# A change to a kernel

A Trainium2 kernel in Tile. Each change is traced through the code before it is run; then its result is given, and at the end why.

## The inputs

From the reference program:

~~~python
D_MODEL = 1024
BATCH = 1
SEQ = 128
DEPTH = 2
DEC_BATCH = 1
DEC_SEQ = 1024
PAST_LEN = 128
GRID_W = 64
BRANCH_W = 512
N_BRANCH = 3
SSM_P = 16
SSM_G = BRANCH_W // SSM_P
SSM_N = 64
N_DIR = 2
FOURIER_GROUPS = 4
FOURIER_C = BRANCH_W // FOURIER_GROUPS
HEAD_DIM = 64
N_HEADS = BRANCH_W // HEAD_DIM
N_KV = 2
KV_GROUP = N_HEADS // N_KV
KV_W = N_KV * HEAD_DIM
Q_BLOCK = 128
ROPE_THETA = 10000.0
EPS = 1e-6
DT_MIN = 1e-3
DT_MAX = 1e-1
SPLITS = (BRANCH_W, 2 * BRANCH_W, 3 * BRANCH_W, 4 * BRANCH_W, 5 * BRANCH_W,
          5 * BRANCH_W + KV_W, 5 * BRANCH_W + 2 * KV_W)
IN_WIDTH = 6 * BRANCH_W + 2 * KV_W
kernel_name = 'hybrid_s5_fnet_gqa_diffusion_step'
~~~

The reference program's inputs, by name, type and shape:

~~~text
x_prompt: float32 [1, 128, 1024]
x_sample: float32 [1, 1024, 1024]
cache_k: float32 [1, 2, 128, 2, 64]
cache_v: float32 [1, 2, 128, 2, 64]
state_ssm: float32 [1, 2, 2, 32, 64, 2]
c: float32 [1, 1024]
c_ctx: float32 [1024]
norm_g: float32 [2, 1024]
ada_w: float32 [2, 1024, 3072]
ada_b: float32 [2, 3072]
w_in: float32 [2, 1024, 3328]
ssm_a_re: float32 [2, 2, 32, 64]
ssm_a_im: float32 [2, 2, 32, 64]
ssm_log_dt: float32 [2, 2, 32]
ssm_b_re: float32 [2, 2, 32, 64, 16]
ssm_b_im: float32 [2, 2, 32, 64, 16]
ssm_c_re: float32 [2, 2, 32, 16, 64]
ssm_c_im: float32 [2, 2, 32, 16, 64]
ssm_d: float32 [2, 512]
glu_w: float32 [2, 512, 1024]
fnet_w: float32 [2, 512, 512]
q_gain: float32 [2, 64]
k_gain: float32 [2, 64]
w_branch: float32 [2, 3, 512, 1024]
merge_w: float32 [2, 1024, 3072]
merge_b: float32 [2, 3072]
w_out: float32 [2, 1024, 1024]
final_g: float32 [1024]
~~~

## The kernel

This version passes the check below. Parts that the changes do not touch are left out, as marked.

~~~python
import math
from contextlib import ExitStack, contextmanager
import numpy as np
import concourse.bass as bass
import concourse.tile as tile
from concourse import mybir
F = mybir.dt.float32
R = mybir.dt.float32r
AF = mybir.ActivationFunctionType
OP = mybir.AluOpType
AX = mybir.AxisListType
PSUM = bass.MemoryType.PSUM
DRAM = bass.MemoryType.DRAM
D = 1024
DEPTH = 2
SP = 128
SL = 1024
NT = SP + SL
BW = 512
KD = D // 128
# ... lines 21 to 25 left out
EPS = 1e-6
TS = [(0, 384), (384, 384), (768, 384)]
# ... lines 28 to 41 left out
    tp = np.array([8 * c + s for s in range(8) for c in range(16)])
# ... lines 43 to 45 left out
    half = np.concatenate([8 * c + 1, 8 * c + 2, 8 * c + 3, 8 * np.arange(64), 8 * np.arange(64) + 4])
    angl = 2 * np.pi * ((half[:, None] * half[None, :]) % 1024) / 1024
    sc = 1.0 / math.sqrt(1024 * 128)
# ... lines 49 to 54 left out
    col = np.tile(np.arange(64), SL // 64).astype(np.float32)
# ... lines 56 to 68 left out
def drive(*gens):
    live = [[0.0, g, float(t)] for g, t in gens]
    while live:
        e = min(live, key=lambda x: x[0])
        try:
            e[0] += (next(e[1]) or 1.0) / e[2]
        except StopIteration:
            live.remove(e)
class Program:
    def __init__(self, ctx, tc, I, O, dbg=None):
        self.ctx, self.tc, self.nc, self.I, self.O, self.dbg = ctx, tc, tc.nc, I, O, dbg or {}
# ... lines 80 to 85 stand in the diff
        return self.sb("jo", [128, 384], bufs=3)
    def jt(self, src):
# ... lines 88 to 90 left out
    def pst(self, tag, shape=(128, 512), dtype=F):
        return self.ps.tile(list(shape), dtype, name=tag, tag=tag, bufs={"pd": 2, "pt": 2, "pv": 1, "pa": 1}[tag])
    def dma(self, out, in_):
        if in_.dtype == R:
            out, in_ = out.bitcast(F), in_.bitcast(F)
        return self.nc.sync.dma_start(out, in_)
# ... lines 97 to 100 left out
    def act(self, out, in_, func=AF.Copy, bias=None, scale=None, accum=None):
        kw = {}
        if bias is not None:
            kw["bias"] = bias
        if scale is not None:
            kw["scale"] = scale
        if accum is not None:
            kw["accum_out"] = accum
        return self.nc.scalar.activation(out, in_, func, **kw)
    def tt(self, out, a, b, op, e=None):
        return (e or self.nc.vector).tensor_tensor(out=out, in0=a, in1=b, op=op)
# ... lines 112 to 115 left out
        return self.tt(out, a, hi.bitcast(F), OP.subtract, e=self.nc.gpsimd)
    def split_sb(self, hi, lo, src):
        self.act(hi, src)
        self.sub_pool(lo, src, hi)
# ... lines 120 to 126 left out
    def mm(self, out, w, x, first=True, last=True, **kw):
        return self.nc.tensor.matmul(out, w, x, start=first, stop=last, **kw)
    def tr(self, out, in_, ident=None):
        i = self.ident if ident is None else ident
        n = in_.shape[0]
        return self.nc.tensor.transpose(out, in_, i[:n, :n])
    def setup(self):
        nc, I = self.nc, self.I
        self.ident = self.sb("ident", [128, 128])
        self.dma(self.ident, I["ident"])
        self.identr = self.sb("identr", [128, 128], R)
# ... lines 138 to 192 stand in the diff
        self.dma(st[:, :nk], ap.rearrange("(k p) n -> p k n", p=128))
        return st, nk
    def wsplit(self, st, nk):
# ... lines 196 to 201 left out
        self.blocks, self.units, self.uload, self.usplit, self.upos = [], [], {}, {}, 0
        self.nl = self.nsplit = 0
    def dense_add(self, blocks):
        for b in blocks:
            b["u"] = []
            for ap in b["w"]:
                b["u"].append(len(self.units))
                self.units.append(ap)
            self.blocks.append(b)
# ... lines 211 to 217 left out
    def dense(self, n):
        for _ in range(n):
            b = self.blocks.pop(0)
            u0 = b["u"][0]
# ... lines 222 to 228 stand in the diff
                    if k % 4 == 0:
                        self.dense_ahead(u)
                    hi, lo = self.usplit[u]
                    self.mm3(ps[:, :w], (hi[:, k % 4], lo[:, k % 4]), b["rhs"](k, j), k == 0, k == nk - 1)
# ... lines 233 to 269 stand in the diff
                for b in range(4):
                    self.mm(pc[:, 2 * b:2 * b + 2], row[:, 128 * b:128 * b + 128], self.sel)
                s = slice(4 * o, 4 * o + 4)
                pcv = pc[:, :8].rearrange("p (m c) -> p m c", c=2)
                self.tt(mod[:, s], pcv, self.fv["ada_b", l][:, s][:, :, None].to_broadcast([128, 4, 2]), OP.add)
                if o in (2, 3):
# ... lines 276 to 291 stand in the diff
                    kk = 4 * h + k
                    self.tr(ps[:, 128 * k:128 * k + 128], xt[:, 128 * kk:128 * kk + 128])
                dst = xT[:, 4 * h:4 * h + 4, 128 * t:128 * t + 128]
                src = ps.rearrange("p (k n) -> p k n", k=4)
# ... lines 296 to 300 left out
    def ssq_alloc(self):
        return [self.sb(f"ssq{j}", [128, 384], pool=self.np_) for j in range(3)]
    def ssq_add(self, acc, j, k, x):
        if k == 0:
            self.act(acc[j], x, AF.Square)
        else:
# ... lines 307 to 345 stand in the diff
    def colblk(self, w, c0, b, nk=8):
        return [w[512 * u:512 * u + 512, c0 + 128 * b:c0 + 128 * b + 128] for u in range(nk // 4)]
    def dma_rows(self, d, b, j, t, store):
        r = slice(128 * b, 128 * b + 128)
        if not isinstance(d, tuple):
            parts = [(d[r, 384 * j:384 * j + 384], t)]
        elif j == 0:
            parts = [(d[0][r], t[:, 0:128]), (d[1][r, 0:256], t[:, 128:384])]
# ... lines 354 to 367 left out
        nc, I, P = self.nc, self.I, self.gp
        V = nc.vector
        S = {}
        def small(n, shape=(128, 32), tmp=True):
            return self.sb("sst_" + n if tmp else "ss_" + n, list(shape), pool=P if tmp else self.ep if n == "EB" else self.sp)
        lam = {}
        for nm in ("re", "im"):
# ... lines 375 to 381 left out
        st = self.sb("ss_st", [32, 2, 64, 2], pool=P)
# ... lines 383 to 394 left out
        th, mag, kk, sn, sh = small("th"), small("mag"), small("kk"), small("sn"), small("sh")
# ... lines 396 to 408 left out
        self.act(sh, th, AF.Sin, scale=0.5)
# ... lines 410 to 421 left out
        t1, t2 = small("t1", (128, 4, 32)), small("t2", (128, 4, 32))
# ... lines 423 to 438 left out
        pT = pw.rearrange("p r k g -> p r g k")
# ... lines 440 to 462 left out
        for nm in ("re", "im"):
# ... lines 464 to 476 left out
        for nm, sgn in (("re", 1.0), ("im", -1.0)):
# ... lines 478 to 492 left out
        U = self.sb("ssU", [128, 8, 145], bufs=2, pool=self.gp)
# ... lines 494 to 498 left out
    def outer(self, a, b, c, d, g0, tag):
        e4 = lambda x: x[:, g0:g0 + 4][:, :, None, :].to_broadcast([128, 4, 16, 8])
        f4 = lambda x: x[:, g0:g0 + 4, :, None].to_broadcast([128, 4, 16, 8])
# ... lines 502 to 508 stand in the diff
        self.H = H = self.sb("A1", [128, 2, 32, 146], F)
        nc.gpsimd.memset(H[:, :, :, 0:1], 0.0)
        Us = {0: self.u_load(a_d, 0)}
        Br, Bi = S["B"][:, :, 0], S["B"][:, :, 1]
        Er, Ei = S["EB"][:, 0], S["EB"][:, 1]
        for i in range(8):
# ... lines 515 to 522 left out
            for r, x in ((0, xr), (1, xi)):
# ... lines 524 to 527 left out
                yield 4 * 109
# ... lines 529 to 535 stand in the diff
                self.act(H[0:64, :, g, 1:146], pr[0:64])
# ... lines 537 to 541 left out
    def scan_gen(self, l):
        S, H = self.S, self.H
        for k in range(128):
            n = 2 if k < 16 else 1
            if n == 2:
                cur, nxt = H[:, :, :, k:k + 18:17], H[:, :, :, k + 1:k + 19:17]
                AR = S["AR"][:, :, :, None].to_broadcast([128, 2, 32, 2])
                AI = S["AI"][:, :, :, None].to_broadcast([128, 2, 32, 2])
            else:
                cur, nxt = H[:, :, :, k + 17:k + 18], H[:, :, :, k + 18:k + 19]
                AR, AI = S["AR"][:, :, :, None], S["AI"][:, :, :, None]
            t1 = self.sb("ss_s1", [128, 2, 32, 2], bufs=2, pool=self.gp)
            t2 = self.sb("ss_s2", [128, 2, 32, 2], bufs=2, pool=self.gp)
            t1, t2 = t1[:, :, :, :n], t2[:, :, :, :n]
            self.tt(t1, AR, cur, OP.mult)
# ... lines 557 to 563 stand in the diff
        H = self.H
        fin = self.sb("ss_fin", [128, 2, 32], pool=self.gp)
        self.act(fin, H[:, :, :, 16])
        o = self.sb("qk_sq", [32, 2, 64, 2], pool=self.gp)
# ... lines 568 to 572 left out
    def ssm_out_gen(self, l, a_d, y_d):
# ... lines 574 to 579 left out
        ca, tp = {}, {}
        U = {}
        def prep(i):
# ... lines 583 to 600 left out
            KV = self.sb("ss_KV", [128, 240], bufs=2, pool=self.gp)
# ... lines 602 to 611 left out
        U[0] = self.u_load(a_d, 0)
        prep(0)
        yield 8 * 100
        for i in range(8):
# ... lines 616 to 621 left out
            if i % 2 == 0:
# ... lines 623 to 637 stand in the diff
                self.dma(y_d[0][r].rearrange("(g p) (t c) -> (p t) g c", p=16, t=8), Y[:, :, 0:16])
                self.dma(y_d[1][r].rearrange("(g p) (t c) -> (p t) g c", p=16, t=8), Y[:, :, 17:145])
    def qkv_tables(self, l):
        nc, I, P = self.nc, self.I, self.gp
# ... lines 642 to 656 left out
    def qkv_gen(self, l, qs_d, k_d, v_d, halves):
        nc, I, P = self.nc, self.I, self.gp
        w = I["w_in"][l]
        g, CG, SG = self.qkt
        for half in halves:
            c0 = C_Q + 384 * (1 - half)
            W = [[self.sb(f"qkW{u}{p}", [128, 4, 384], R, pool=P) for p in range(2)] for u in range(2)]
# ... lines 664 to 684 stand in the diff
                if half == 0:
# ... lines 686 to 693 left out
                for ty, h0, h1 in types:
# ... lines 695 to 699 left out
                    self.tt(q3[:, h0:h1], x3[:, h0:h1], CG[:, ty, s][:, None, :].to_broadcast([128, m, 64]), OP.mult)
# ... lines 701 to 707 stand in the diff
                self.sub_pool(qt[:, :nq, 1], q3[:, :nq], qt[:, :nq, 0])
                if half == 0:
                    if t == 0:
                        nk_ = self.O[2][0, l].rearrange("(c s) k e -> s c (k e)", s=8)
                        nv_ = self.O[3][0, l].rearrange("(c s) k e -> s c (k e)", s=8)
                        for s in range(8):
                            self.dma(nk_[s], qr[16 * s:16 * s + 16, 128:256])
# ... lines 715 to 732 stand in the diff
                    for k in range(8):
                        hs = (self.hh[j][:, k, o:o + 128], self.hl[j][:, k, o:o + 128])
                        self.mm3(ps[:, :384], hs, (W[k // 4][0][:, k % 4], W[k // 4][1][:, k % 4]), k == 0, k == 7)
# ... lines 736 to 746 stand in the diff
        self.dma(kc[:, 128:256], self.I["cache_k"][0, l].rearrange("t k e -> t (k e)"))
# ... lines 748 to 754 stand in the diff
        v3 = vf.rearrange("p (k e) -> p k e", e=64)
# ... lines 756 to 758 left out
    def k_split(self, k3, t, k_d):
        P = self.gp
        kk = self.sb("qk_kk", [128, 2, 2, 2, 64], R, bufs=2, pool=P)
# ... lines 762 to 773 stand in the diff
    def fnet_tables(self):
        self.dftl = [self.sb(f"fn_t{i}", [128, 4, 512], R, pool=self.gp) for i in range(4)]
# ... lines 776 to 783 left out
    def fnet_gen(self, l, f_d, zf):
        nc, P = self.nc, self.gp
        V = nc.vector
        for g in range(4):
# ... lines 788 to 817 left out
            pq = self.ps.tile([128, 3, 512], F, name="pa", tag="pa", bufs=1)
# ... lines 819 to 827 left out
            Q = self.sb("fn_Q", [128, 512], bufs=1, pool=P)
# ... lines 829 to 845 left out
        nc, G = self.nc, self.gp
# ... lines 847 to 850 left out
        self.act(dst, src, AF.Exp, bias=mx[:, 0:1], accum=mx[:, 1:2])
# ... lines 852 to 857 left out
    def attn_gen(self, l, qs_d, k_d, v_d, sgc_d, zc_d):
        G = self.gp
        KV, Q, Y, PT = {}, {}, {}, {}
# ... lines 861 to 869 left out
        def scores(i):
            h, s = i
            K = KV["k", h // 4]
            ps = self.ps.tile([128, 3, 512], F, name="pa", tag="pa", bufs=1)
# ... lines 874 to 876 left out
            P = self.sb("at_P", [128, 1152], bufs=2, pool=G)
# ... lines 878 to 900 left out
        def prompt(h):
# ... lines 902 to 905 left out
            P = self.sb("at_P", [128, 1152], bufs=2, pool=G)
# ... lines 907 to 963 left out
    def pool(self, attr, l, sfx=""):
        with self.tc.tile_pool(name=f"{attr}{sfx}{l}", bufs=1) as p:
            setattr(self, attr, p)
            yield
# ... lines 968 to 973 stand in the diff
        dt_ = lambda n, shape, ty=F: self.dp.tile(list(shape), ty, name=f"{n}{l}")
        f_d, za_d, zb_d, zc_d = (dt_(n, (512, NT)) for n in ("fd", "zad", "zbd", "zcd"))
        a_d, y_d = ((dt_(n + "p", (512, SP)), dt_(n + "l", (512, SL))) for n in ("ad", "yd"))
        sg_d = [dt_(f"sgd{i}_", (512, NT)) for i in range(3)]
        qs_d = dt_("qsd", (8, 128, NT), R)
        k_d = dt_("kd", (2, 2, 128, 1280), R)
# ... lines 980 to 983 left out
            return lambda k, j: (zf()[:, 0, k, 384 * j:384 * j + 384], zf()[:, 1, k, 384 * j:384 * j + 384])
# ... lines 985 to 992 stand in the diff
                th = {}
                def evb(j, ps, th=th):
# ... lines 995 to 1006 left out
        def fw_blocks():
            out = []
            for b in range(4):
                def ev(j, ps, b=b):
# ... lines 1011 to 1013 left out
                    self.dma(rows(zb_d, b, j), o)
                out.append(dict(w=self.colblk(I["fnet_w"][l], 0, b, 4), nk=4, rhs=zrhs(lambda: zt["f"]), evac=ev))
# ... lines 1016 to 1022 stand in the diff
                else:
                    th[j] = t
            return dict(w=self.colblk(I["merge_w"][l], 1024 * n, b), nk=8, rhs=self.rhs_h, evac=ev)
        def proj_block(n, b, th, key):
            def ev(j, ps):
                t = self.jt(rows(th["d"], b, j)) if "d" in th else th.pop(j)
                pt = self.jt(rows(t_d[n - 1], b, j)) if n > 0 else None
                o = self.jo()
                self.stt(o, t, 1.0, ps, OP.add, OP.mult)
                if n > 0:
                    self.tt(o, o, pt, OP.add)
                if n < 2:
                    self.dma(rows(t_d[n], b, j), o)
                else:
                    self.act(self.mh[j][:, b], o, scale=0.5)
                    self.stt(self.ml[j][:, b], o, 0.5, self.mh[j][:, b].bitcast(F), OP.mult, OP.subtract)
            return dict(w=self.colblk(I["w_branch"][l, n], 0, b, 4), nk=4, rhs=zrhs(lambda: zt[key]), evac=ev)
        def merge_blocks(n, key):
            out = []
            for b in range(8):
# ... lines 1043 to 1053 stand in the diff
                    xo = nx["x"]
                    xi = self.jt(rows(self.xT_d[l], b, j))
                    for (o, w, c) in (((0, 128, 0), (128, 256, 1)) if j == 0 else ((0, 384, 1),)):
                        s = slice(384 * j + o, 384 * j + o + w)
# ... lines 1058 to 1066 stand in the diff
        self.dense_add(self.store_blocks(w_in, C_FIN, 4, f_d, AF.Copy))
# ... lines 1068 to 1088 stand in the diff
                self.qkt = self.qkv_tables(l)
# ... lines 1090 to 1108 stand in the diff
            run(self.zload_gen(za_d, zt["a"]))
            def merges():
                yield from self.dense(8)
                zt["b"] = self.sb("A1", [128, 2, 4, NT], R)
# ... lines 1113 to 1128 stand in the diff
                self.debug(f"{nm}{l}", dd[1], (slice(None), slice(SP, NT)))
# ... lines 1130 to 1141 stand in the diff
                yt = []
                for k in range(4):
                    kk = 4 * h + k
# ... lines 1145 to 1155 stand in the diff
                    for s in range(8):
                        self.dma(yp[s], yo[i][16 * s:16 * s + 16])
# ... lines 1158 to 1186 stand in the diff
_OUTS = [(1, 128, 1024), (1, 1024, 1024), (1, 2, 128, 2, 64), (1, 2, 128, 2, 64), (1, 2, 2, 32, 64, 2)]
# ... lines 1188 to 1191 left out
    arrays, I = {}, {}
# ... lines 1193 to 1203 left out
~~~

## The check

Each version is built for the chip and then run in the instruction-level simulator with its race detector on. The run must end, and the outputs must be finite and agree with the reference within bounds. A version can fail by a data race, a semaphore race, a deadlock, NaN or inf, wrong values, a read of memory that it has not written, or a refusal by the build. The simulator fills memory that was never written with NaN and refuses most reads of bytes that still belong to an earlier tile. Tile gives a tile its slot at its first write; tiles of one tag take their slots in the order in which the code first writes them, while other ready work may be reordered; a deadlock over slots is found when the kernel is built.

## Change 1, to the kernel above

~~~diff
--- before.py
+++ after.py
@@ -80,6 +80,7 @@
         self.perm = ctx.enter_context(tc.tile_pool(name="perm", bufs=1))
         self.ps = ctx.enter_context(tc.tile_pool(name="ps", bufs=1, space=PSUM))
         self.dp = ctx.enter_context(tc.tile_pool(name="dr", bufs=1, space=DRAM))
+        self.hh, self.hl = {}, {}
     def sb(self, tag, shape, dtype=F, bufs=1, pool=None):
         return (pool or self.perm).tile(shape, dtype, name=tag, tag=tag, bufs=bufs)
     def jo(self):
@@ -138,55 +139,51 @@
         nc.gpsimd.dma_start(self.identr, I["ident"])
         self.ones = self.sb("ones", [128, 1])
         nc.vector.memset(self.ones, 1.0)
-        self.half = self.sb("half", [128, 8])
-        nc.gpsimd.memset(self.half, -0.5)
-        L = DEPTH
-        self.rows = {}
-        n = 0
-        plan = []
-        for l in range(L):
-            for nm, ap, k in (("norm_g", I["norm_g"][l], 8), ("ada_b", I["ada_b"][l], 24), ("merge_b", I["merge_b"][l], 24)):
-                plan.append(((nm, l), ap, k))
-        plan.append((("c", 0), I["c"][0], 8))
-        plan.append((("c_ctx", 0), I["c_ctx"], 8))
-        plan.append((("final_g", 0), I["final_g"], 8))
-        tiles, off, cur = [], 0, []
-        for key, ap, k in plan:
-            if off + k > 128:
-                tiles.append(cur)
-                cur, off = [], 0
-            cur.append((key, ap, k, off))
+        self.half9 = self.sb("half", [128, 9])
+        nc.gpsimd.memset(self.half9, -0.5)
+        self.half = self.half9[:, :8]
+        vecs = [("c", I["c"][0], 8), ("c_ctx", I["c_ctx"], 8), ("norm_g", I["norm_g"], 16), ("ada_b", I["ada_b"], 48),
+                ("merge_b", I["merge_b"], 48)]
+        st = self.sb("fvst", [128, 128], pool=self.xp)
+        off = 0
+        self.fv = {}
+        col = self.sb("fv", [128, 128])
+        for nm, ap, k in vecs:
+            self.dma(st[off:off + k], ap.rearrange("l (k p) -> (l k) p" if len(ap.shape) == 2 else "(k p) -> k p", p=128))
+            n = k // DEPTH
+            for l in range(1 if len(ap.shape) == 1 else DEPTH):
+                self.fv[nm, l] = col[:, off + n * l:off + n * l + (n if len(ap.shape) == 2 else k)]
             off += k
-        tiles.append(cur)
-        self.fv = {}
-        for ti, cur in enumerate(tiles):
-            st = self.sb("fvst", [128, 128], bufs=1)
-            tot = cur[-1][3] + cur[-1][2]
-            for key, ap, k, off in cur:
-                self.dma(st[off:off + k, :], ap.rearrange("(k p) -> k p", p=128))
-            ps = self.pst("pv")
-            self.tr(ps[:, :tot], st[:tot, :])
-            col = self.sb(f"fv{ti}", [128, 128])
-            self.act(col[:, :tot], ps[:, :tot])
-            for key, ap, k, off in cur:
-                self.fv[key] = col[:, off:off + k]
-        self.hmb = []
-        for l in range(L):
-            t = self.sb(f"hmb{l}", [128, 24])
-            nc.vector.tensor_scalar(t, self.fv["merge_b", l], 0.5, None, op0=OP.mult)
-            self.hmb.append(t)
+        ps = self.pst("pv")
+        self.tr(ps[:, :off], st[:off])
+        self.act(col[:, :off], ps[:, :off])
         self.mods = {}
         self.sel = self.sb("sel", [4, 2])
         self.dma(self.sel, I["sel"])
-        sc = self.sb("silc", [128, KD, 2])
+        self.silc = self.sb("silc", [128, KD, 4])
+        nc.gpsimd.memset(self.silc, 0.0)
+        sc = self.silc[:, :, 0:2]
         self.act(sc[:, :, 0], self.fv["c_ctx", 0], AF.Silu)
         self.act(sc[:, :, 1], self.fv["c", 0], AF.Silu)
         self.sc4 = self.sb("sc4", [128, KD, 4], R)
         self.act(self.sc4[:, :, 0:2], sc)
         self.tt(self.sc4[:, :, 2:4], sc, self.sc4[:, :, 0:2].bitcast(F), OP.subtract)
+        self.hmb = []
+        for l in range(DEPTH):
+            t = self.sb(f"hmb{l}", [128, 24])
+            nc.vector.tensor_scalar(t, self.fv["merge_b", l], 0.5, None, op0=OP.mult)
+            self.hmb.append(t)
         self.dmask = self.sb("dmask", [128, 16])
         self.dma(self.dmask, I["dmask"])
-        self.xT_d = [self.dp.tile([D, NT], F, name=f"xTd{l}") for l in range(L)]
+        self.xT_d = [self.dp.tile([D, NT], F, name=f"xTd{l}") for l in range(DEPTH)]
+    def vec_cols(self, v):
+        st = self.sb("fgst", [8, 128], pool=self.xp)
+        self.dma(st, v.rearrange("(k p) -> k p", p=128))
+        ps = self.pst("pv")
+        self.tr(ps[:, :8], st)
+        col = self.sb("fg", [128, 8], pool=self.xp)
+        self.act(col, ps[:, :8])
+        return col
     def wload(self, ap):
         nk = ap.shape[0] // 128
         st = self.sb("wst", [128, 4, 128], bufs=4)
@@ -222,7 +219,9 @@
             nk = b["nk"]
             if b.get("pre"):
                 b["pre"]()
-            for j, (o, w) in enumerate(TS):
+            js = b.get("js", (0, 1, 2))
+            for j in js:
+                w = TS[j][1]
                 ps = self.pst("pd")
                 for k in range(nk):
                     u = u0 + k // 4
@@ -233,37 +232,45 @@
                     if k % 4 == 3 and k < nk - 1:
                         yield 4 * 3 * 163
                 b["evac"](j, ps[:, :w])
-                if j == 2:
+                if j == js[-1]:
                     for u in b["u"]:
                         self.usplit.pop(u)
                 yield 4 * 3 * 163
-    def ada_gen(self, l, pool):
-        nc, I = self.nc, self.I
-        mod = self.sb(f"mod{l}", [128, 24, 2])
-        A = self.sb(f"modA{l}", [128, 8, 2])
-        self.mods[l] = dict(A=A, B=mod[:, 0:8], G=mod[:, 16:24])
-        order = [2, 0, 3, 1, 4, 5]
-        units = [(o, k) for o in order for k in range(8)]
+    def ada_gen(self, l, pool, parts, bufs=3, first=False):
+        I = self.I
+        if l not in self.mods:
+            mod = self.sb(f"mod{l}", [128, 24, 2])
+            A = self.sb(f"modA{l}", [128, 8, 2])
+            self.mods[l] = dict(mod=mod, A=A, B=mod[:, 0:8], G=mod[:, 16:24])
+        mod, A = self.mods[l]["mod"], self.mods[l]["A"]
+        units = [(o, k) for o in parts for k in range(4)]
         ld = {}
         def load(i):
             o, k = units[i]
-            st = self.sb("aw", [128, 512], bufs=4, pool=pool)
-            self.dma(st, I["ada_w"][l, 128 * k:128 * k + 128, 512 * o:512 * o + 512])
+            st = self.sb("aw", [128, 2, 512], bufs=bufs, pool=pool)
+            self.dma(st, I["ada_w"][l, 256 * k:256 * k + 256, 512 * o:512 * o + 512].rearrange("(a p) n -> p a n", p=128))
             ld[i] = st
-        for i in range(3):
+        for i in range(bufs - 1):
             load(i)
         for i, (o, k) in enumerate(units):
-            if i + 3 < 48:
-                load(i + 3)
+            if i + bufs - 1 < len(units):
+                load(i + bufs - 1)
             if k == 0:
                 ps = self.ps.tile([128, 3, 512], F, name="pa", tag="pa", bufs=1)[:, 0]
             st = ld.pop(i)
-            w = self.sb("awr", [128, 2, 512], R, bufs=2, pool=pool)
-            self.act(w[:, 0], st)
-            self.tt(w[:, 1], st, w[:, 0].bitcast(F), OP.subtract)
-            for a in range(2):
-                self.mm(ps[0:4, :], self.sc4[:, k], w[:, a], k == 0 and a == 0, k == 7 and a == 1)
-            if k == 7:
+            for h in range(2):
+                ends = (k == 0 and h == 0, k == 3 and h == 1)
+                if first and h == 0:
+                    self.mm(ps[0:4, :], self.silc[:, 2 * k + h], st[:, h], *ends)
+                else:
+                    w = self.sb("awr", [128, 2, 512], R, bufs=3 if first else 2, pool=pool)
+                    self.act(w[:, 0], st[:, h])
+                    self.tt(w[:, 1], st[:, h], w[:, 0].bitcast(F), OP.subtract)
+                    self.mm(ps[0:4, :], self.sc4[:, 2 * k + h], w[:, 0], ends[0], False)
+                    self.mm(ps[0:4, :], self.sc4[:, 2 * k + h], w[:, 1], False, ends[1])
+                if h == 0:
+                    yield 2 * 216
+            if k == 3:
                 row = self.sb("adarow", [4, 512], bufs=1, pool=pool)
                 self.act(row, ps[0:4, :])
                 pc = self.pst("pt")
@@ -276,16 +283,20 @@
                     g = slice(4 * (o - 2), 4 * (o - 2) + 4)
                     self.stt(A[:, g], mod[:, s], 1.0, self.fv["norm_g", l][:, g][:, :, None].to_broadcast([128, 4, 2]), OP.add, OP.mult)
             yield 2 * 216
-    def load_x_gen(self, xT):
+    def load_x(self):
         I = self.I
+        self.xtok = []
+        for j in range(3):
+            xt = self.sb(f"hl{j}", [128, KD, 384]).rearrange("p k n -> p (k n)").rearrange("p (t d) -> p t d", t=3)
+            for t in range(3 * j, 3 * j + 3):
+                src = (I["x_prompt"][0] if t == 0 else I["x_sample"][0]).rearrange("(c s) d -> s c d", s=8)
+                self.dma(xt[:, t % 3], src if t == 0 else src[t - 1])
+                self.xtok.append(xt[:, t % 3])
+    def x_gen(self, xT, ssq):
+        scr = self.sb("hh2", [128, KD, 384]).rearrange("p k n -> p (k n)")
         for t in range(9):
-            xt = self.sb("xtok", [128, D], bufs=2, pool=self.xp)
-            if t == 0:
-                src = I["x_prompt"][0].rearrange("(c s) d -> s c d", s=8)
-                for s in range(8):
-                    self.dma(xt[16 * s:16 * s + 16], src[s])
-            else:
-                self.dma(xt, I["x_sample"][0].rearrange("(c s) d -> s c d", s=8)[t - 1])
+            xt = self.xtok[t]
+            self.act(scr[:, D * (t % 3):D * (t % 3) + D], xt, AF.Square, accum=ssq[:, t:t + 1])
             for h in range(2):
                 ps = self.pst("pt")
                 for k in range(4):
@@ -307,39 +318,65 @@
             sq = self.sb("sq", [128, 384], bufs=2, pool=self.np_)
             self.act(sq, x, AF.Square)
             self.tt(acc[j], acc[j], sq, OP.add)
+    def rstd_cols(self, ssq, n):
+        ms = self.sb("ms", [128, 9], bufs=2)
+        self.nc.vector.tensor_scalar(ms[:, :n], ssq, 1.0 / D, EPS, op0=OP.mult, op1=OP.add)
+        r = self.sb("rs", [128, 9], bufs=2)
+        self.tt(r[:, :n], ms[:, :n], self.half9[:, :n], OP.pow, e=self.nc.gpsimd)
+        return r
+    def rstd_rows(self, r, bufs=2):
+        pb = self.pst("pt")
+        for i in range(3):
+            self.tr(pb[:, 128 * i:128 * i + 128], r[:, i:i + 1].to_broadcast([128, 128]))
+        rb = self.sb("rb", [128, 384], bufs=bufs, pool=self.np_)
+        self.act(rb, pb[:, :384])
+        return rb
     def rstd_of(self, acc, j):
-        nc = self.nc
         ps = self.pst("pv")
         for i in range(3):
             self.mm(ps[:, i:i + 1], acc[j][:, 128 * i:128 * i + 128], self.ones)
-        ms = self.sb("ms", [128, 3], bufs=2)
-        nc.vector.tensor_scalar(ms, ps[:, :3], 1.0 / D, EPS, op0=OP.mult, op1=OP.add)
-        r = self.sb("rs", [128, 3], bufs=2)
-        self.tt(r, ms, self.half[:, :3], OP.pow, e=nc.gpsimd)
-        pb = self.pst("pt")
-        for i in range(3):
-            self.tr(pb[:, 128 * i:128 * i + 128], r[:, i:i + 1].to_broadcast([128, 128]))
-        rb = self.sb("rb", [128, 384], bufs=2, pool=self.np_)
-        self.act(rb, pb[:, :384])
-        return rb
-    def h_tiles(self):
-        self.hh = [self.sb(f"hh{j}", [128, KD, 384], R) for j in range(3)]
-        self.hl = [self.sb(f"hl{j}", [128, KD, 384], R) for j in range(3)]
-    def h_gen(self, l, xT, acc):
-        nc = self.nc
+        return self.rstd_rows(self.rstd_cols(ps[:, :3], 3))
+    def h_tiles(self, js=(0, 1, 2)):
+        for j in js:
+            self.hh[j] = self.sb(f"hh{j}", [128, KD, 384], R)
+            self.hl[j] = self.sb(f"hl{j}", [128, KD, 384], R)
+    def h_unit(self, l, j, k, src, tmp, act_mod, pool_lo):
         A, B = self.mods[l]["A"], self.mods[l]["B"]
-        self.h_tiles()
-        for j in range(3):
+        for (o, w, c) in (((0, 128, 0), (128, 256, 1)) if j == 0 else ((0, 384, 1),)):
+            if act_mod:
+                self.act(tmp[:, o:o + w], src[:, o:o + w], AF.Identity, scale=A[:, k, c:c + 1], bias=B[:, k, c:c + 1])
+            else:
+                self.nc.vector.tensor_scalar(tmp[:, o:o + w], src[:, o:o + w], A[:, k, c:c + 1], B[:, k, c:c + 1],
+                                             op0=OP.mult, op1=OP.add)
+        self.act(self.hh[j][:, k], tmp)
+        self.tt(self.hl[j][:, k], tmp, self.hh[j][:, k].bitcast(F), OP.subtract, e=self.nc.gpsimd if pool_lo else None)
+    def xr_tile(self):
+        return self.sb("xr", [128, 384], bufs=3, pool=self.np_)
+    def h_gen(self, l, xT, acc, js):
+        for j in js:
+            self.h_tiles((j,))
             rb = self.rstd_of(acc, j)
             for k in range(KD):
-                x = xT[:, k, 384 * j:384 * j + 384]
-                xr = self.sb("xr", [128, 384], bufs=2, pool=self.np_)
-                self.tt(xr, x, rb, OP.mult)
-                hf = self.sb("hf", [128, 384], bufs=2, pool=self.np_)
-                for (o, w, c) in (((0, 128, 0), (128, 256, 1)) if j == 0 else ((0, 384, 1),)):
-                    nc.vector.tensor_scalar(hf[:, o:o + w], xr[:, o:o + w], A[:, k, c:c + 1], B[:, k, c:c + 1],
-                                            op0=OP.mult, op1=OP.add)
-                self.split_sb(self.hh[j][:, k], self.hl[j][:, k], hf)
+                xr = self.xr_tile()
+                self.tt(xr, xT[:, k, 384 * j:384 * j + 384], rb, OP.mult)
+                self.h_unit(l, j, k, xr, xr, k % 2 == 0, False)
+                yield 500
+    def rb_first_gen(self, xT, ssq):
+        r = self.rstd_cols(ssq, 9)
+        self.rb = [self.rstd_rows(r[:, 3 * j:3 * j + 3], 3) for j in range(3)]
+        self.h_tiles()
+        self.xr0 = self.sb("xr0", [128, KD, 384], pool=self.xp)
+        for k in range(KD):
+            self.tt(self.xr0[:, k], xT[:, k, 0:384], self.rb[0], OP.mult)
+            yield 500
+    def h_first_gen(self, xT, js, ks):
+        for j in js:
+            for k in ks:
+                xr = self.xr_tile()
+                src = self.xr0[:, k] if j == 0 else xr
+                if j > 0:
+                    self.tt(xr, xT[:, k, 384 * j:384 * j + 384], self.rb[j], OP.mult)
+                self.h_unit(0, j, k, src, xr, k % 2 == 0, k % 4 == 3)
                 yield 500
     def rhs_h(self, k, j):
         return self.hh[j][:, k], self.hl[j][:, k]
@@ -502,7 +539,7 @@
         x = self.sb("ss_o" + tag, [128, 4, 16, 8], bufs=1, pool=self.gp)
         y = self.sb("ss_o2", [128, 4, 16, 8], bufs=1, pool=self.gp)
         self.tt(x, e4(a), f4(b), OP.mult)
-        self.tt(y, e4(c), f4(d), OP.mult)
+        self.tt(y, e4(c), f4(d), OP.mult, e=self.nc.gpsimd)
         return x, y
     def state_gen(self, l, a_d):
         nc, S = self.nc, self.S
@@ -529,7 +566,7 @@
             U = Us[i // 2]
             for q in range(4):
                 g = g0 + q
-                ps = self.pst("pv")
+                ps = self.pst("pv") if q % 2 else self.ps.tile([128, 3, 512], F, name="pa", tag="pa", bufs=1)[:, 0]
                 for r in range(2):
                     self.mm(ps[:, 145 * r:145 * r + 145], BA[:, r, q], U[:, g % 8])
                 pr = ps[:, :290].rearrange("p (r c) -> p r c", r=2)
@@ -557,7 +594,7 @@
             self.tt(t2, AI, cur[:, ::-1], OP.mult)
             self.tt(t1, t1, nxt, OP.add)
             self.tt(nxt, t1, t2, OP.add)
-            if k == 15:
+            if k == 40:
                 self.finals(l)
             yield 800
     def finals(self, l):
@@ -623,15 +660,18 @@
                 Y = self.sb("ss_Y", [128, 8, 145], bufs=1, pool=self.gp)
             for q in range(4):
                 g = g0 + q
+                if q % 2 == 0:
+                    pp = self.pst("pv") if q else self.ps.tile([128, 3, 512], F, name="pa", tag="pa", bufs=1)[:, 0]
                 Hg = self.sb("ss_Hg", [128, 2, 145], bufs=2, pool=self.gp)
                 nc.vector.tensor_copy(Hg[0:64], H[0:64, :, g, 0:145])
                 nc.vector.tensor_copy(Hg[64:128, :, 16:145], H[64:128, :, g, 145:16:-1])
                 nc.vector.tensor_copy(Hg[64:128, :, 0:16], H[64:128, :, g, 15::-1])
-                ps = self.pst("pv")
-                self.mm(ps[:, :145], tp[i][:, q].rearrange("p c t -> p (c t)"), U[i // 2][:, g % 8], True, False)
+                ps = pp[:, 145 * (q % 2):145 * (q % 2) + 145]
+                self.mm(ps, tp[i][:, q].rearrange("p c t -> p (c t)"), U[i // 2][:, g % 8], True, False)
                 for r in range(2):
-                    self.mm(ps[:, :145], ca[i][:, r, q].rearrange("p c t -> p (c t)"), Hg[:, r], False, r == 1)
-                self.act(Y[:, g % 8], ps[:, :145], AF.Gelu_apprx_tanh)
+                    self.mm(ps, ca[i][:, r, q].rearrange("p c t -> p (c t)"), Hg[:, r], False, r == 1)
+                if q % 2:
+                    self.act(Y[:, g % 8 - 1:g % 8 + 1], pp[:, :290].rearrange("p (a c) -> p a c", a=2), AF.Gelu_apprx_tanh)
                 yield 3 * 246
             if i % 2 == 1:
                 r = slice(128 * (i // 2), 128 * (i // 2) + 128)
@@ -664,21 +704,25 @@
             for u in range(2):
                 for b in range(3):
                     st, _ = self.wload(w[512 * u:512 * u + 512, c0 + 128 * b:c0 + 128 * b + 128])
-                    self.split_sb(W[u][0][:, :, 128 * b:128 * b + 128], W[u][1][:, :, 128 * b:128 * b + 128], st)
-                    yield 10
+                    c = slice(128 * b, 128 * b + 128)
+                    self.act(W[u][0][:, :, c], st)
+                    self.tt(W[u][1][:, :, c], st, W[u][0][:, :, c].bitcast(F), OP.subtract, e=nc.gpsimd if b == 1 else None)
+                    yield 1000
             nh = 4 if half == 0 else 6
             n = nh * 64
             nq, hq0 = (2, 6) if half == 0 else (6, 0)
             types = ((0, 0, 2), (1, 2, 4)) if half == 0 else ((0, 0, 6),)
             late = {}
             def post(t, ps):
-                sq = self.sb("qk_sq", [128, 384], bufs=1, pool=P)
-                self.act(sq[:, :n], ps[:, :n], AF.Square)
+                sq = self.sb("qk_j", [128, 64], bufs=1, pool=P)
                 ss = self.sb("qk_ss", [128, 8], bufs=2, pool=P)
-                nc.vector.tensor_reduce(out=ss[:, :nh], in_=sq[:, :n].rearrange("p (h e) -> p h e", e=64), axis=AX.X, op=OP.add)
+                for h in range(nh):
+                    self.act(sq, ps[:, 64 * h:64 * h + 64], AF.Square, accum=ss[:, h:h + 1])
                 nc.vector.tensor_scalar(ss[:, :nh], ss[:, :nh], 1.0 / HD, EPS, op0=OP.mult, op1=OP.add)
                 rs = self.sb("qk_rs", [128, 8], bufs=2, pool=P)
                 self.tt(rs[:, :nh], ss[:, :nh], self.half[:, :nh], OP.pow, e=nc.gpsimd)
+                return rs
+            def post2(t, ps, rs):
                 xn = self.sb("qk_xn", [128, 384], bufs=1, pool=P)
                 x3 = xn[:, :n].rearrange("p (h e) -> p h e", e=64)
                 fin = []
@@ -701,7 +745,7 @@
                     t2 = self.sb("qk_sq", [128, 384], bufs=1, pool=P)
                     sgb = SG[:, ty, s].rearrange("p (i e) -> p i e", e=2)[:, None].to_broadcast([128, m, 32, 2])
                     xsw = x3[:, h0:h1].rearrange("p h (i e) -> p h i e", e=2)[:, :, :, ::-1]
-                    self.tt(t2[:, :64 * m].rearrange("p (h i e) -> p h i e", h=m, e=2), xsw, sgb, OP.mult)
+                    self.tt(t2[:, :64 * m].rearrange("p (h i e) -> p h i e", h=m, e=2), xsw, sgb, OP.mult, e=nc.gpsimd)
                     self.tt(qr[:, 64 * h0:64 * h1], qr[:, 64 * h0:64 * h1], t2[:, :64 * m], OP.add)
                 qt = self.sb("qk_qt", [128, 6, 2, 64], R, bufs=2, pool=P)
                 self.act(qt[:, :nq, 0], q3[:, :nq])
@@ -715,18 +759,20 @@
                             self.dma(nv_[s], vf[16 * s:16 * s + 16])
                     fin.append(self.k_split(q3[:, 2:4], t, k_d))
                 def tail():
+                    pa = self.ps.tile([128, 3, 512], R, name="pa", tag="pa", bufs=1)
                     for f in fin:
-                        f()
+                        f(pa[:, 2])
                     for h in range(0, nq, 4):
                         m = min(4, nq - h)
-                        pT = self.pst("pv", dtype=R)
+                        pT = pa[:, h // 4]
                         for i in range(m):
                             self.tr(pT[:, 128 * i:128 * i + 128], qt[:, h + i].rearrange("p a e -> p (a e)"), self.identr)
-                        qo = self.sb("qk_qo", [128, 4, 128], R, bufs=1, pool=P)
+                        qo = self.sb("qk_qo", [128, 4, 128], R, bufs=2, pool=P)
                         self.act(qo[:, :m], pT[:, :128 * m].bitcast(F).rearrange("p (h n) -> p h n", n=128))
                         self.dma(qs_d[hq0 + h:hq0 + h + m, :, 128 * t:128 * t + 128].rearrange("h p n -> p h n"), qo[:, :m])
                 return tail
-            for t in range(11):
+            held = {}
+            for t in range(12):
                 if t < 9:
                     j, o = t // 3, 128 * (t % 3)
                     ps = self.pst("pt")
@@ -736,11 +782,13 @@
                         if k == 3:
                             yield 12 * 163
                     yield 12 * 163
-                if t >= 2:
-                    late.pop(t - 2)()
+                if t >= 3:
+                    late.pop(t - 3)()
                     yield 300
+                if 1 <= t < 10:
+                    late[t - 1] = post2(t - 1, *held.pop(t - 1))
                 if t < 9:
-                    late[t] = post(t, ps)
+                    held[t] = (ps, post(t, ps))
         if 1 in halves:
             return
         kc = self.sb("qk_qr", [128, 384], bufs=1, pool=P)
@@ -748,7 +796,7 @@
         vc = self.sb("qk_vf", [128, 128], bufs=1, pool=P)
         self.dma(vc, self.I["cache_v"][0, l].rearrange("t k e -> t (k e)"))
         self.v_split(vc, 9, v_d)
-        self.k_split(kc[:, 128:256].rearrange("p (k e) -> p k e", e=64), 9, k_d)()
+        self.k_split(kc[:, 128:256].rearrange("p (k e) -> p k e", e=64), 9, k_d)(self.pst("pv", dtype=R))
         yield 400
     def v_split(self, vf, t, v_d):
         vv = self.sb("qk_vv", [128, 2, 2, 64], R, bufs=2, pool=self.gp)
@@ -762,12 +810,11 @@
         kb = k3[:, :, None, :].to_broadcast([128, 2, 2, 64])
         self.act(kk[:, 0], kb)
         self.tt(kk[:, 1], kb, kk[:, 0].bitcast(F), OP.subtract)
-        def tail():
-            pT = self.pst("pv", dtype=R)
+        def tail(pT):
             for a in range(2):
                 for kv in range(2):
                     self.tr(pT[:, 128 * (2 * kv + a):128 * (2 * kv + a) + 128], kk[:, a, kv].rearrange("p u e -> p (u e)"), self.identr)
-            ko = self.sb("qk_qo", [128, 4, 128], R, bufs=1, pool=P)
+            ko = self.sb("qk_qo", [128, 4, 128], R, bufs=2, pool=P)
             self.act(ko, pT.bitcast(F).rearrange("p (h n) -> p h n", n=128))
             self.dma(k_d[:, :, :, 128 * t:128 * t + 128].rearrange("k a p n -> p (k a) n"), ko)
         return tail
@@ -968,6 +1015,16 @@
     def run_all(self, g):
         for _ in g:
             pass
+    def some(self, g, n):
+        for _ in range(n):
+            yield next(g)
+    def run_some(self, g, n):
+        for _ in range(n):
+            next(g, None)
+    def open_ssm(self, l):
+        self.spool, self.epool = ExitStack(), ExitStack()
+        self.spool.enter_context(self.pool("sp", l))
+        self.epool.enter_context(self.pool("ep", l))
     def layer(self, l, cs):
         nc, I = self.nc, self.I
         w_in = I["w_in"][l]
@@ -985,8 +1042,8 @@
         zt = {}
         def rows(d, b, j):
             return d[128 * b:128 * b + 128, 384 * j:384 * j + 384]
-        def th_tile():
-            return self.sb("th", [128, 384], bufs=3, pool=self.gp)
+        def th_tile(tag="th", bufs=3):
+            return self.sb(tag, [128, 384], bufs=bufs, pool=self.gp)
         def glu_blocks():
             out = []
             for b in range(4):
@@ -1016,7 +1073,7 @@
             return out
         def gate_block(n, b, th):
             def ev(j, ps):
-                t = self.jo() if "d" in th else th_tile()
+                t = self.jo() if "d" in th else th_tile("thc", 24) if n == 2 else th_tile()
                 self.act(t, ps, AF.Tanh, bias=self.hmb[l][:, 8 * n + b:8 * n + b + 1], scale=0.5)
                 if "d" in th:
                     self.dma(rows(th["d"], b, j), t)
@@ -1043,11 +1100,11 @@
                 th = {}
                 out += [gate_block(n, b, th), proj_block(n, b, th, key)]
             return out
-        thc = {"d": dt_("thc", (D, NT))}
+        thc = [{} for _ in range(8)]
         tha = {"d": dt_("tha", (D, NT))}
         G = self.mods[l]["G"]
         nx = {}
-        def out_blocks():
+        def out_blocks(js):
             out = []
             for b in range(8):
                 def ev(j, ps, b=b):
@@ -1058,9 +1115,10 @@
                         self.stt(xo[:, b, s], ps[:, o:o + w], G[:, b, c:c + 1], xi[:, o:o + w], OP.mult, OP.add)
                     s = slice(384 * j, 384 * j + 384)
                     self.ssq_add(nx["acc"], j, b, xo[:, b, s])
-                    if j == 2 and l + 1 < DEPTH:
-                        self.dma(self.xT_d[l + 1][128 * b:128 * b + 128, :], xo[:, b])
-                out.append(dict(w=self.colblk(I["w_out"][l], 0, b), nk=8,
+                    if j == js[-1] and l + 1 < DEPTH:
+                        s = slice(384 * js[0], 384 * j + 384)
+                        self.dma(self.xT_d[l + 1][128 * b:128 * b + 128, s], xo[:, b, s])
+                out.append(dict(w=self.colblk(I["w_out"][l], 0, b), nk=8, js=js,
                                 rhs=lambda k, j: (self.mh[j][:, k], self.ml[j][:, k]), evac=ev))
             return out
         self.dense_add(self.store_blocks(w_in, C_AIN, 4, a_d, AF.Copy))
@@ -1068,21 +1126,27 @@
         self.dense_add(self.store_blocks(w_in, C_AG, 4, sg_d[0], AF.Silu))
         self.dense_add(self.store_blocks(w_in, C_FG, 4, sg_d[1], AF.Silu))
         self.dense_add(self.store_blocks(w_in, C_CG, 4, sg_d[2], AF.Silu))
-        self.dense_add([gate_block(0, b, tha) for b in range(4)])
+        self.dense_add([gate_block(0, b, tha) for b in range(5)])
         self.dense_add(glu_blocks())
-        self.dense_add([gate_block(0, b, tha) for b in range(4, 8)])
+        self.dense_add([gate_block(0, b, tha) for b in range(5, 8)])
         self.dense_add(fw_blocks())
         self.dense_add([proj_block(0, b, tha, "a") for b in range(8)])
         self.dense_add(merge_blocks(1, "b"))
-        self.dense_add([gate_block(2, b, thc) for b in range(8)])
-        self.dense_add([proj_block(2, b, thc, "c") for b in range(8)])
-        self.dense_add(out_blocks())
+        self.dense_add([gate_block(2, b, thc[b]) for b in range(8)])
+        self.dense_add([proj_block(2, b, thc[b], "c") for b in range(8)])
+        self.dense_add(out_blocks((0, 1)))
+        self.dense_add(out_blocks((2,)))
         run = self.run_all
-        with self.pool("sp", l):
-            with self.pool("ep", l):
-                with self.pool("gp", l, "s"):
-                    run(self.ssm_setup_gen(l))
-                run(self.dense(4))
+        with self.spool:
+            with self.epool:
+                if l == 0:
+                    with self.pool("gp", l, "s"):
+                        drive((self.dense(4), 62), (self.ssm_setup_gen(l), 2))
+                else:
+                    run(self.dense(4))
+                if l == 0:
+                    for k in range(KD):
+                        self.dma(self.xT_d[0][128 * k:128 * k + 128, :], self.xT0[:, k])
                 with self.pool("gp", l, "m"):
                     drive((self.dense(4), 47), (self.state_gen(l, a_d), 30))
             with self.pool("gp", l, "q"):
@@ -1090,19 +1154,21 @@
                 def qkv():
                     yield from self.qkv_gen(l, qs_d, k_d, v_d, (0,))
                     yield from self.qkv_gen(l, qs_d, k_d, v_d, (1,))
-                drive((self.scan_gen(l), 103), (qkv(), 78), (self.dense(4), 47))
+                q = qkv()
+                self.run_some(q, 6)
+                drive((self.scan_gen(l), 103), (self.dense(9), 106))
+                drive((q, 78), (self.dense(2), 24))
             with self.pool("gp", l, "o"):
-                drive((self.dense(8), 94), (self.ssm_out_gen(l, a_d, y_d), 31))
+                drive((self.dense(5), 59), (self.ssm_out_gen(l, a_d, y_d), 31))
         with self.pool("gp", l, "u"):
             zt["y"] = self.sb("A1", [128, 2, 4, NT], R)
-            run(self.dense(4))
+            run(self.dense(1))
             run(self.zload_gen(y_d, zt["y"]))
-            side = [(self.ada_gen(l + 1, self.gp), 25)] if l + 1 < DEPTH else []
-            drive((self.dense(8), 47), *side)
+            drive((self.dense(8), 47), (self.ada_gen(l, self.gp, (4, 5)), 8))
         with self.pool("gp", l, "f"):
             self.fnet_tables()
             zt["f"] = self.sb("A1", [128, 2, 4, NT], R)
-            drive((self.dense(4), 47), (self.fnet_gen(l, f_d, zt["f"]), 40))
+            drive((self.dense(3), 35), (self.fnet_gen(l, f_d, zt["f"]), 40))
             run(self.dense(4))
         with self.pool("gp", l, "a"):
             zt["a"] = self.sb("A1", [128, 2, 4, NT], R)
@@ -1113,16 +1179,30 @@
                 yield from self.zload_gen(zb_d, zt["b"])
                 yield from self.dense(16)
             drive((merges(), 188), (self.attn_gen(l, qs_d, k_d, v_d, sg_d[2], zc_d), 200))
+        with self.pool("gp", l, "c"):
             zt["c"] = self.sb("A1", [128, 2, 4, NT], R)
             run(self.zload_gen(zc_d, zt["c"]))
             run(self.dense(8))
             self.h_tiles()
-            self.mh, self.ml = self.hh, self.hl
+            self.mh, self.ml = dict(self.hh), dict(self.hl)
             run(self.dense(8))
+        if l + 1 < DEPTH:
+            self.open_ssm(l + 1)
         self.np_ = cs.enter_context(self.tc.tile_pool(name=f"np{l}", bufs=1))
         nx["x"] = self.sb("A1", [128, KD, NT])
         nx["acc"] = self.ssq_alloc()
-        run(self.dense(8))
+        if l + 1 < DEPTH:
+            with self.pool("gp", l + 1, "s"):
+                drive((self.dense(8), 62), (self.ssm_setup_gen(l + 1), 2), (self.ada_gen(l + 1, self.np_, (2, 0, 3, 1)), 15))
+        else:
+            run(self.dense(8))
+        if l + 1 < DEPTH:
+            side = self.h_gen(l + 1, nx["x"], nx["acc"], (0, 1))
+        else:
+            self.xp = cs.enter_context(self.tc.tile_pool(name="xp2", bufs=1))
+            self.fgain = self.vec_cols(I["final_g"])
+            side = self.final_gen(nx["x"], nx["acc"], (0, 1))
+        drive((self.dense(8), 31), (side, 20))
         for nm, dd in (("ad", a_d), ("yd", y_d), ("fd", f_d), ("zad", za_d), ("zbd", zb_d), ("zcd", zc_d), ("sgd0", sg_d[0]), ("td1", t_d[1])):
             if isinstance(dd, tuple):
                 self.debug(f"{nm}{l}", dd[0], (slice(None), slice(0, SP)))
@@ -1130,12 +1210,12 @@
             else:
                 self.debug(f"{nm}{l}", dd)
         return nx["x"], nx["acc"]
-    def final(self, xT, acc):
+    def final_gen(self, xT, acc, js):
         nc = self.nc
         yp = self.O[0][0].rearrange("(c s) d -> s c d", s=8)
         ys = self.O[1][0].rearrange("(c s) d -> s c d", s=8)
-        gf = self.fv["final_g", 0]
-        for j in range(3):
+        gf = self.fgain
+        for j in js:
             rb = self.rstd_of(acc, j)
             yo = [self.sb("yo", [128, D], bufs=3, pool=self.xp) for _ in range(3)]
             for h in range(2):
@@ -1145,11 +1225,16 @@
                     y = self.sb("yt", [128, 384], bufs=6, pool=self.xp)
                     self.stt(y, xT[:, kk, 384 * j:384 * j + 384], gf[:, kk:kk + 1], rb, OP.mult, OP.mult)
                     yt.append(y)
+                yield 2000
                 for i in range(3):
                     ps = self.pst("pt")
                     for k in range(4):
                         self.tr(ps[:, 128 * k:128 * k + 128], yt[k][:, 128 * i:128 * i + 128])
-                    self.act(yo[i][:, 512 * h:512 * h + 512], ps)
+                    if i == 1:
+                        nc.vector.tensor_copy(yo[i][:, 512 * h:512 * h + 512], ps)
+                    else:
+                        self.act(yo[i][:, 512 * h:512 * h + 512], ps)
+                    yield 4 * 109
             for i in range(3):
                 t = 3 * j + i
                 if t == 0:
@@ -1158,29 +1243,35 @@
                 else:
                     self.dma(ys[t - 1], yo[i])
     def run(self):
-        self.setup()
+        self.open_ssm(0)
         with ExitStack() as cs:
             self.np_ = cs.enter_context(self.tc.tile_pool(name="np", bufs=1))
             self.xp = cs.enter_context(self.tc.tile_pool(name="xp", bufs=1))
-            xT = self.sb("A1", [128, KD, NT])
-            drive((self.load_x_gen(xT), 8), (self.ada_gen(0, self.xp), 41))
-            for k in range(KD):
-                self.dma(self.xT_d[0][128 * k:128 * k + 128, :], xT[:, k])
-            acc = self.ssq_alloc()
-            for j in range(3):
-                for k in range(KD):
-                    self.ssq_add(acc, j, k, xT[:, k, 384 * j:384 * j + 384])
-            self.run_all(self.h_gen(0, xT, acc))
+            self.setup()
+            self.load_x()
+            self.xT0 = xT = self.sb("A1", [128, KD, NT])
+            ssq = self.sb("ssqt", [128, 9], pool=self.xp)
+            ada = self.ada_gen(0, self.xp, (2, 0, 3, 1), 4, True)
+            next(ada)
+            self.run_all(self.x_gen(xT, ssq))
+            def early():
+                yield from self.rb_first_gen(xT, ssq)
+                yield from self.h_first_gen(xT, [0, 1, 2], range(0, 4))
+            side = early()
+            for i, _ in enumerate(ada):
+                if i >= 8:
+                    self.run_some(side, 1 + i % 2)
+            self.run_all(side)
+            self.run_all(self.h_first_gen(xT, [0, 1, 2], range(4, 8)))
         for l in range(DEPTH):
             for j in range(3):
                 self.debug(f"hh{l}", self.hh[j].bitcast(F), (slice(None), slice(None), slice(384 * j, 384 * j + 384)))
             with ExitStack() as cs:
                 xT, acc = self.layer(l, cs)
                 if l + 1 < DEPTH:
-                    self.run_all(self.h_gen(l + 1, xT, acc))
+                    self.run_all(self.h_gen(l + 1, xT, acc, (2,)))
                 else:
-                    self.xp = cs.enter_context(self.tc.tile_pool(name="xp2", bufs=1))
-                    self.final(xT, acc)
+                    self.run_all(self.final_gen(xT, acc, (2,)))
 _INS = ["x_prompt", "x_sample", "cache_k", "cache_v", "state_ssm", "c", "c_ctx", "norm_g", "ada_w", "ada_b", "w_in",
         "ssm_a_re", "ssm_a_im", "ssm_log_dt", "ssm_b_re", "ssm_b_im", "ssm_c_re", "ssm_c_im", "ssm_d", "glu_w", "fnet_w",
         "q_gain", "k_gain", "w_branch", "merge_w", "merge_b", "w_out", "final_g"]
~~~

### Trace

1. Hunks in order.
- `__init__`: `hh`, `hl` become dicts.
- `setup`: one `fvst` tile in `xp`, `col` [128,128], `half9`, `silc`; new `vec_cols`.
- `dense`: per-block `js`.
- `ada_gen`: `parts`, `aw` [128,2,512], plain fp32 matmul when `first`; PSUM `pa`.
- `load_x`, `x_gen`: tokens in tags `hl0..2`, scratch in `hh2`, `ssq` columns.
- `rstd_*`, `h_*`: split up; `rb` bufs 2 or 3, `xr0`.
- `outer`, `state_gen`, `scan_gen`, `ssm_out_gen`: GpSimd product, `pa`/`pv` alternation, `finals` at k=40, paired PSUM groups.
- `qkv_gen`, `k_split`: `post`/`post2`, `tail` takes `pa`, `qk_qo` bufs 2.
- `layer`: block counts, `thc` in SBUF (24 slots), pools, moved `xT_d[0]` store, moved `ada_gen`.
- `final_gen`, `run`: generators, new order.

2. `setup`. Rows: 8+8+16+48+48 = 128, so `st` is fully written. `ada_b`: off 32, n=24, layer 1 takes columns 56..80, matching `(l k) p`. `silc` is memset, then columns 0:2 are written; columns 2:4 stay 0. With `sc4` = [hi, hi, lo, lo], `sel` must add rows 2:4 to rows 0:2, so the `silc` matmul adds its whole product into rows 0:2 and zero below. `ends` gives start at k=0,h=0 and stop on the last `w[:, 1]` matmul.

3. Slots at the start. Does `h_tiles()` in `rb_first_gen` block on live tiles? `hl{j}` (xtok) is read only in `x_gen`, and `hh2` (`scr`) is only written there; `run_all` finishes it before `side` starts. `aw` bufs 4: three loads, then load(i+3) needs the slot of unit i-1, whose readers are already written.

4. Does `h_first_gen` read `A`/`B` before they are written? 16 units, two yields each, 32 yields; `next(ada)` takes the first, so enumerate index i is yield i+1. Part 2 ends at yield 7 (i=6), part 0 at yield 15 (i=14). `side` starts at i=8; steps taken: 1,2,1,2,1,2 through i=13 gives 9 steps. `rb_first_gen` yields 8 times, so step 9, at i=13, is `h_first_gen` j=0, k=0. Yield 14 is the `h == 0` yield of unit 7, the last unit of part 0, which comes before `if k == 3`. On that count `B[:, 0]` would be read unwritten.

5. Recount of step 4. Unit u yields at 2u (mid) and 2u+1 (end). `next(ada)` consumes yield 0; i=0 is yield 1; i=13 is yield 14, the mid yield of unit 7. Steps per i: `1 + i % 2`: i=8→1, 9→2, 10→1, 11→2, 12→1, 13→2. Cumulative: 1, 3, 4, 6, 7, 9. Each `next` runs to one yield. Steps 1..8 are the eight `xr0` products (k=0..7). Step 9 resumes after the eighth yield, leaves `rb_first_gen`, and runs `h_unit(0, 0, 0, ...)`. The count stands.

6. What that unit reads. k=0 gives `act_mod` true: `self.act(..., AF.Identity, scale=A[:, k, c:c + 1], bias=B[:, k, c:c + 1])`. `A[:, 0:4]` comes from o=2 and is written at unit 3. `B=mod[:, 0:8]`, so the bias is `mod[:, 0, 0:1]` and `mod[:, 0, 1:2]`. The writer is `self.tt(mod[:, s], pcv, ...)` with `s = slice(4 * o, 4 * o + 4)`, o=0, inside `if k == 3:`. Units are `(o, k) for o in parts for k in range(4)` with parts (2,0,3,1): o=0 is units 4..7, and k=3 is unit 7. Its order: h=0 matmul, `yield`, h=1 matmuls, then the `k == 3` block. At yield 14 that block has not been traced. `mod0` at that point holds only columns 8..12 (o=2). So in program order the read of `mod[:, 0]` precedes its write; dependency tracking makes the write wait for the read. `mod0` is a `perm` tag used by no earlier tile, so the bytes were never written.

7. Is every yield counted? The printed body has two: `if h == 0: yield 2 * 216` and the closing `yield 2 * 216`. The lines between, 270 to 275 of the old file, are printed as context and hold none. `rb_first_gen` has one `yield 500` per k over `range(KD)` = 8, and its preamble shares step 1. At i=14 part 0 is complete, so steps 10 onward (j=0, k=1..3, then j=1, 2) read written columns. One unit is hit: `hh0[:, 0]` and `hl0[:, 0]`, tokens 0..383.

8. How it shows. The check lists a read of unwritten memory as its own failure, and says such memory is filled with NaN; refusal is stated for bytes of an earlier tile. Here the bias is NaN, `tmp` becomes NaN, then `hh[0][:, 0]`, and every matmul with `rhs_h(0, 0)`. Whether the simulator stops at the read itself or at the NaN is not settled by the kernel's lines.

9. Correction to steps 4 to 8: `h_first_gen` allocates `xr`, and `src` is `xr0[:, 0]`, both fine; no change there. The remaining question is the enumerate offset, tested once more against the last trip: 31 items, i=30 is yield 31. i=13 is therefore yield 14 = 2·7, mid unit 7. No correction results.

10. Block counts. Added: 20 + 5 + glu + 3 + 4 + 8 + 16 + 8 + 8 + 16. Consumed: 4+4+9+2+5 = 24, then 1 → 25; `dense(8)` is glu (old count 4+4+4+8+4 = 24, then 8), 3 gates, 4 fw, 8+16, 8, 8, 8, 8. These agree.

11. `G = mod[:, 16:24]` is written by parts (4,5) in pool "u", before `out_blocks`. Layer 1's `mods[1]` is created in layer 0's tail, parts 2,0,3,1 fully driven before `h_gen(l + 1, ...)`.

12. Slot waits later on. `h_gen` js (0,1) rewrites `hh0`, `hh1` while `out_blocks((2,))` read only index 2, `mh[2]` and `ml[2]`. `thc`: 8×3 = 24 tiles, 24 slots, 36 KiB. `pt` in `qkv_gen`: trip t writes ps(t), whose slot held ps(t-2), last read by `post2(t-2)` in trip t-1; two slots suffice. `run_some(q, 6)` covers exactly the six W yields, so `pa` is not shared with `q` meanwhile.

13. PSUM pairs in `ssm_out_gen`: the q=0 group finishes (stop at r=1) before q=1's start clears the bank's bits; data stays, and both are read together. `finals` reads `H[..., 16]`, last written at k=15. The `xT_d[0]` store precedes `state_gen`'s first write of `A1`.

14. Build risks: tag `rb` has bufs 3 in pool `np` and 2 in `np{l}`, different pools. SBUF totals depend on left-out lines and cannot be formed; `ssm_setup_gen` yields are also left out.

15. Weighing. The one fault found is certain on every schedule: `h_unit(0, 0, 0)` takes its bias from `mod0[:, 0]` one yield before that column is written. A build refusal for space is possible but unsupported by printed lines. The access is a read of never-written bytes inside a live tile, so the forecast is a failure as an unwritten read, with NaN in `hh0` as the second possibility.

Verdict before the run: it reads memory that it has not written, or goes out of bounds (chance of passing: 7 in 100).

### Result

The version read memory that it had not written, or went out of bounds.

~~~text
RuntimeError: Attempt to read data for sbuf tensor mod0_124 (id: 23) accessed memory that's uninitialized
~~~

## Trying a fix

Step 6 found this fault: `mod0_124` is tile `mod0`, read as bias `B[:, 0]` by `h_unit(0, 0, 0)` at `i` 13, mid unit 7, before part 0's write. The repair must hold side step 9 until `i` 14; starting `side` one item later does so.

~~~diff
--- before.py
+++ after.py
@@ -1260,5 +1260,5 @@
             side = early()
             for i, _ in enumerate(ada):
-                if i >= 8:
+                if i >= 9:
                     self.run_some(side, 1 + i % 2)
             self.run_all(side)
~~~

From `i` 9 the cumulative side steps are 2, 3, 5, 6, 8 and, at `i` 14, 9. Item 14 is yield 15, after unit 7's `k == 3` block, so `B[:, 0:4]` is written; `A[:, 0:4]` was written at unit 3. No tile or space is added, and later steps need the same columns. The first fault may hide another in code not yet simulated, though the block, slot and bank counts show none. Chance of passing: 84 in 100.

The patched version passed the check.

The run confirms the order and brings no second fault to light; the patched version was not run on a chip. The patch cures the fault: `mod[:, 0]` is now written before it is read. It gives up one item of overlap, and `side` still ends inside the loop over `ada`. There is no slack: step 9 falls on the first safe item, 14. Starting `h_first_gen` apart from `rb_first_gen` would be another place to mend.

## Why change 1 failed

The deciding rule comes from the code and the run: generators are traced in the order in which they are stepped, so a read traced before its write has no write to wait for, and dependency tracking only makes the later write wait for the read.

Before the change, `h_gen(0, ...)` ran only after `drive` had exhausted `ada_gen`.

By the code a chip would be harmed too (not run): leftover SBUF bytes would be the bias for `hh[0][:, 0]`.

The trace in hindsight. Steps 4 to 6 decided it, and their count holds.

The first result settles the doubt of step 8: the simulator stops at the read itself, so the NaN chain through `tmp` was not run. It also settles the space part of step 14: the build accepted the space and the tags.

Step 2 inferred the contents of `sel`, which are not printed. Step 10 took the `glu_blocks` count of 8 from the old consumption, and step 12 placed the last read of `ps` in `post2`, partly left out. The patched version keeps these lines and passes.

To carry over. When a change interleaves a producer generator with a consumer generator by hand-set step counts, number the yields of both, including any taken by an earlier `next`, and check that the consumer's first read of each slice is traced after the line that writes it.
